# A change to a kernel

A Trainium2 kernel in raw Bass. Each change is traced through the code before it is run; then its result is given, and at the end why.

## The inputs

From the reference program:

~~~python
D_MODEL = 2048
BATCH = 1
SEQ = 256
DEPTH = 2
POOL_WIDTH = D_MODEL // 2
POOL_WINDOWS = (2, 4, 8, 16)
POOL_GROUP = POOL_WIDTH // len(POOL_WINDOWS)
HEAD_DIM = 128
N_HEADS = (D_MODEL - POOL_WIDTH) // HEAD_DIM
N_KV = 2
GROUP_SIZE = N_HEADS // N_KV
ATT_WIDTH = N_HEADS * HEAD_DIM
KV_WIDTH = N_KV * HEAD_DIM
CMP_LEN = 32
CMP_STRIDE = 16
SLC_LEN = 64
SLC_TOPK = 16
WIN = 512
Q_BLOCK = 128
SLC_Q_CHUNK = 32
D_FF = -(-8 * D_MODEL // (3 * 256)) * 256
IN_COLS = POOL_WIDTH + ATT_WIDTH + 6 * KV_WIDTH + 3 * N_HEADS
NORM_EPS = 1e-6
NEG_INF = -1e30
FORCE_BONUS = 1e3
kernel_name = "hymba_pool_nsa_alibi_adaln_block"
_drawn_inputs = setup_inputs
def setup_inputs(seed: int = 0) -> dict:
    key = jax.random.key(seed)
    ks = jax.random.split(key, 17)
    f32 = jnp.float32
    nrm = lambda k, shape, s: jax.random.normal(k, shape, f32) * s
    L = DEPTH
    return {
        "x": nrm(ks[0], (BATCH, SEQ, D_MODEL), 1.0),
        "c": nrm(ks[1], (BATCH, D_MODEL), 1.0),
        "w_ada": nrm(ks[2], (L, D_MODEL, 6 * D_MODEL), 0.5 * D_MODEL ** -0.5),
        "b_ada": nrm(ks[3], (L, 6 * D_MODEL), 0.02),
        "norm_g": 1.0 + nrm(ks[4], (L, 2, D_MODEL), 0.05),
        "w_in": nrm(ks[5], (L, D_MODEL, IN_COLS), D_MODEL ** -0.5),
        "q_gain": 1.0 + nrm(ks[6], (L, HEAD_DIM), 0.05),
        "k_gain": 1.0 + nrm(ks[7], (L, 3, HEAD_DIM), 0.05),
        "pe_cmp": nrm(ks[8], (L, 2, CMP_LEN, HEAD_DIM), 0.5),
        "w_cmp1": nrm(ks[9], (L, 2, CMP_LEN * HEAD_DIM, HEAD_DIM), (CMP_LEN * HEAD_DIM) ** -0.5),
        "w_cmp2": nrm(ks[10], (L, 2, HEAD_DIM, HEAD_DIM), HEAD_DIM ** -0.5),
        "w_pool": nrm(ks[11], (L, len(POOL_WINDOWS), POOL_GROUP, POOL_GROUP), POOL_GROUP ** -0.5),
        "pool_scale": 1.0 + nrm(ks[12], (L, POOL_WIDTH), 0.05),
        "w_out": nrm(ks[13], (L, D_MODEL, D_MODEL), D_MODEL ** -0.5),
        "w_gate_up": nrm(ks[14], (L, D_MODEL, 2 * D_FF), D_MODEL ** -0.5),
        "w_down": nrm(ks[15], (L, D_FF, D_MODEL), D_FF ** -0.5),
    }
def setup_inputs(seed=0):
    import zlib
    import numpy as np
    out = dict(_drawn_inputs(seed))
    spreads = {}
    factors = {'q_gain': 8.0, 'k_gain': 8.0, 'pool_scale': 4.175}
    for name, (base, spread) in spreads.items():
        noise = np.random.default_rng([zlib.crc32(name.encode()), seed]).standard_normal(out[name].shape)
        drawn = base * np.exp(spread * noise) if base else spread * noise
        out[name] = __import__('jax').numpy.asarray(drawn.astype(out[name].dtype))
    for name, factor in factors.items():
        out[name] = (out[name] * factor).astype(out[name].dtype)
    return out
~~~

## The kernel

This version passes the check below. Parts that the changes do not touch are left out, as marked.

~~~python
from collections import namedtuple
from contextlib import ExitStack
import numpy as np
import concourse.bass as bass
from concourse import mybir
ALU = mybir.AluOpType
ACT = mybir.ActivationFunctionType
F32 = mybir.dt.float32
F32R = mybir.dt.float32r
I32 = mybir.dt.int32
X = mybir.AxisListType.X
P = 128
D, T, DEPTH = 2048, 256, 2
TOKS = T // P
KT = D // P
POOL, HEADS, KV, DH = 1024, 8, 2, 128
REP = HEADS // KV
POOL_WINDOWS = (2, 4, 8, 16)
PG = POOL // len(POOL_WINDOWS)
CMP_LEN, CMP_STRIDE = 32, 16
# ... lines 21 to 30 left out
T_U0, T_POOL, T_PASS2, T_MLP = 26, (32, 37), 44, 52
# ... lines 32 to 41 left out
TILES = T_MLP + PARTS * PART_TILES + LAST_TILES
# ... lines 43 to 57 left out
NSTEP = 16
# ... lines 59 to 77 left out
S_USE = ordered(
    [(0, 0, "kv"), (13, 0, "logits"), (15, MID, "gates turned"), (28, MID, "q 1")]
    + [(STEP_PERIODS[n], SIDE, f"scores {n}") for n in range(NSTEP)]
    + [(STEP_PERIODS[4 * u + 4], MID, f"cmp probs {u}") for u in range(4)]
    + [(POOLED_AT[i], MID, f"pooled {i}") for i in range(4)])
M_USE = ordered(
    [(0, 0, "kv"), (14, 0, "hidden"), (24, SIDE, "hidden turned"), (25, MID, "cmp out"),
     (27, MID, "cmp scores 0"), (29, MID, "cmp scores 1")]
    + [(GATE_AT[n], MID, f"gate {n}") for n in range(2)])
A_USE = ordered(
# ... lines 88 to 90 left out
    + [(STEP_PERIODS[n + 1], SIDE, f"probs {n}") for n in range(NSTEP)]
    + [(MIX_AT[i], MID, f"mix {i}") for i in range(4)]
    + [(50 + j, 0, f"norm2 {j}") for j in range(0, 8, 2)])
B_USE = ordered(
    [(-9 + j, 0, f"norm1 {j}") for j in range(1, 8, 2)]
    + [(11, SIDE, "kv 0"), (14, SIDE, "kv 1"), (16, SIDE, "kv 2"), (24, SIDE, "q 0")]
    + [(STEP_PERIODS[4 * u + 2], SIDE, f"heads {u}") for u in range(4)]
    + [(50 + j, 0, f"norm2 {j}") for j in range(1, 8, 2)])
A_MLP, B_MLP = len(A_USE), len(B_USE)
# ... lines 100 to 104 left out
ADA_K = D // 2
# ... lines 106 to 115 left out
def ada_order():
    return [AdaHalf(g.layer, g.vec, g.first + f, a, i, a * g.n + f)
            for i, g in enumerate(ADA_GROUPS) for a in range(2) for f in range(g.n)]
ADA_GROUPS = ada_groups()
ADA = ada_order()
GROUP = 8
# ... lines 122 to 130 stand in the diff
    mlp = T_MLP + PART_TILES
    stages = [(0, ROOM[0], 12), (0, {t: 2 for t in range(T_MLP + 7, mlp)}, 4),
              (0, {t: 1 + ((t - mlp) % 3 == 2 or t - mlp in (3, 6)) for t in range(mlp, TILES - 1)}, 16),
              (1, ROOM[1], 4),
              (1, {T_MLP + j: 2 - (j >= 7 and j % 2) for j in range(3, PART_TILES)}, 4)]
    sums, q = {}, FIRST_HALVES
    for layer, room, groups in stages:
        end = q + groups * GROUP
        for t in sorted(room):
            n = min(room[t], end - q)
            if n:
                sums[layer, t] = range(q, q + n)
            q += n
        assert q == end, "no room"
# ... lines 145 to 168 stand in the diff
        if q == FIRST_HALVES - 1:
            last = {s: (0, b) for s, (_, b) in last.items()}
    return out
# ... lines 172 to 177 stand in the diff
SCALE_GROUPS = [g for g in ADA_GROUPS if g.vec in (SC1, SC2)]
GATE_GROUPS = [g for g in ADA_GROUPS if g.vec in (G1, G2)]
CV = {"pool_scale": 0, "q_gain": 8, "k_gain": 9, "pe": 12}
CV_N = 76
NV_GAIN = 6 * KT * DEPTH
# ... lines 183 to 187 left out
def constants():
# ... lines 189 to 195 left out
    cmp = k[:, K_CMP:K_SEEN].reshape(P, KV, TOKS, REP, NC)
    for g in range(KV):
        for q in range(TOKS):
            for r in range(REP):
# ... lines 200 to 206 left out
def pool_matrices():
    out = np.zeros((P, len(POOL_WINDOWS), 3 * P), np.float32)
    t = np.arange(T)
    for i, w in enumerate(POOL_WINDOWS):
        count = np.minimum(t + 1, w)
# ... lines 212 to 218 left out
        self.layer = self.part = None
# ... lines 220 to 226 left out
    def __init__(self, sem, per_layer, per_part=0, start=0):
        self.sem, self.per_layer, self.per_part, self.start = sem, per_layer, per_part, start
    def at(self, here, n):
        return here.value(n + self.start, self.per_layer, self.per_part)
class Bank:
    def __init__(self, tile, full, free):
        self.tile, self.full, self.free = tile, full, free
def build(nc, x_in, x_turned, stream, w_ada, vec, vec_all, c_row, const, gate_row, out):
    ctx = ExitStack()
    with ctx:
        def sb(name, shape, dt=F32):
            return ctx.enter_context(nc.sbuf_tensor(name, shape, dt))
        def count(name, per_layer=0, per_part=0, start=0):
            return Count(ctx.enter_context(nc.semaphore(name)), per_layer, per_part, start)
# ... lines 241 to 246 left out
        ada = [sb(f"ada{s}", [P, ADA_K]) for s in range(ADA_RING)]
# ... lines 248 to 254 left out
        bufb = sb("bufb", [P, 2, 512])
        uc = sb("uc", [P, 1024])
        kT = sb("kT", [P, 2, KV, T])
        val = sb("val", [P, TOKS, 2, KV * DH])
# ... lines 259 to 261 left out
        pcT = sb("pcT", [NC, REP * P])
        kcT = sb("kcT", [P, KV, 16])
        vcmp = sb("vcmp", [NC, KV, DH])
        hid = sb("hid", [P, 2, BLK])
        pc = sb("pc", [P, KV, TOKS * REP, NC])
# ... lines 267 to 269 left out
        ss, ss_win = sb("ss", [P, TOKS, 4]), sb("ss_win", [P, TOKS, 4])
        root, root_err = sb("root", [P, 8]), sb("root_err", [P, 8])
        m8, f8 = sb("m8", [P, 8]), sb("f8", [P, 8])
        nmax, sums, fac = sb("nmax", [P, 2, 2]), sb("sums", [P, 2, 2]), sb("fac", [P, 2, 2])
        ada_buf = [a[:] for a in ada]
        ada_buf += [qT[:, tok].rearrange("p h t -> p (h t)") for tok in range(TOKS)]
# ... lines 276 to 281 stand in the diff
        ps = [ctx.enter_context(nc.psum_tensor(f"ps{b}", [P, 512], F32)) for b in range(8)]
        a_uses, b_uses = A_MLP + PARTS * 3 + 2, B_MLP + PARTS * 3 + 2
        bank_s = Bank(ps[4], count("s_full", len(S_USE)), count("s_free", len(S_USE), 0, 1))
        bank_m = Bank(ps[7], count("m_full", len(M_USE)), count("m_free", len(M_USE), 0, 1))
        bank_a = Bank(ps[5], count("a_full", a_uses, 3), count("a_free", a_uses, 3, 1))
        bank_b = Bank(ps[6], count("b_full", b_uses, 3), count("b_free", b_uses, 3, 1))
        raw_landed = [count(f"raw_landed{s}", 4 * TILES, 4 * PART_TILES) for s in range(4)]
        raw_free = [count(f"raw_free{s}", TILES // 4, PART_TILES // 4) for s in range(4)]
# ... lines 290 to 296 stand in the diff
        lo_ready = count("lo_ready", HALVES, PART_HALVES)
        gemm_done = count("gemm_done", 2 * HALVES, 2 * PART_HALVES, 8)
        chunk_free = [count(f"chunk_free{b}", CHUNKS // 2, PART_CHUNKS // 2, 1) for b in range(4)]
        stage_ready = count("stage_ready", STAGES)
        rs_ready, norm_staged = count("rs_ready"), count("norm_staged", 16)
# ... lines 302 to 311 left out
        ada_summed = count("ada_summed")
# ... lines 313 to 316 left out
        exped, fac_ready, p_ready = count("exped", NSTEP), count("fac_ready", NSTEP), count("p_ready", NSTEP)
# ... lines 318 to 325 left out
        gate_part = (bufb[0:KT, 0, 0:P], pooledT[0:KT, 0, 0:P])
        def gate_last(layer, n):
            return max(q for q, h in enumerate(ADA) if (h.layer, h.vec) == (layer, (G1, G2)[n]))
# ... lines 329 to 335 left out
        def step_of(n):
            u = n // REP
# ... lines 338 to 341 left out
        def _(sp):
            sp.dma_start(nv[:], vec_all).then_inc(nv_landed.sem, 16)
            sp.dma_start(x[:].rearrange("p q d -> p (q d)"), x_turned).then_inc(turned_landed.sem, 16)
            sp.dma_start(k_sb[:], const).then_inc(first_landed.sem, 16)
            flat = stream.rearrange("l t p c -> (l t) p c")
            def load(n):
                s, cols = n % 4, tile_cols(n % TILES)
                if n in RAW_AFTER:
                    sp.wait_ge(ada_summed.sem, RAW_AFTER[n])
# ... lines 351 to 356 left out
                sp.dma_start(raw[s][:, 0:cols], flat[n, :, 0:cols]).then_inc(raw_landed[s].sem, 16)
            def spread_gate(layer, n):
# ... lines 359 to 361 left out
                if i == 0:
                    sp.wait_ge(ada_summed.sem, GATE_FREE)
# ... lines 364 to 369 left out
            for layer in range(DEPTH):
                for t in range(TILES):
                    if t not in DIRECT and layer * TILES + t + 4 < DEPTH * TILES:
                        load(layer * TILES + t + 4)
                    for d in FREED_LATE.get(t, ()):
# ... lines 375 to 387 left out
        def _(pool):
            for q, (s, _, before) in enumerate(ADA_SLOT[:FIRST_HALVES]):
                if before is not None:
                    pool.wait_ge(ada_summed.sem, before + 1)
                pool.dma_start(ada_buf[s], w_ada[q]).then_inc(ada_first[s].sem, 16)
            def load_ada(q):
                s, _, before = ADA_SLOT[q]
                if before is not None:
                    pool.wait_ge(ada_summed.sem, before + 1)
                pool.dma_start(ada_buf[s], w_ada[q]).then_inc(ada_landed[s].sem, 16)
            here = Place()
            for q in range(FIRST_HALVES, FIRST_HALVES + len(FIRST_RING)):
                load_ada(q)
            for layer in range(DEPTH):
                here.layer = layer
                for t in range(TILES):
# ... lines 404 to 422 stand in the diff
            def chunk(c):
                out = []
                for tok in range(TOKS):
                    b = chunk_bank(c, tok)
                    out.append((ps[b], chunk_free[b].sem, chunk_free[b].at(here, c // 2)))
                return out
            def window_chunk():
                return [(bank.tile, bank.free.sem, bank.free.at(here, uses["kv"]))
                        for bank, uses in ((bank_s, S_USE), (bank_m, M_USE))]
            def block_of(t, banks, rows, first, last, a, tok, within=None):
# ... lines 433 to 436 left out
                for k in range(2):
                    if k == 1 and within is not None:
# ... lines 439 to 442 left out
                    end = last and a == 1 and k == 1
# ... lines 444 to 452 left out
            def tile(t, banks, rows, first, last, between=None):
                for a in range(2):
                    split_ready(t, a)
                    for tok in range(TOKS):
                        block_of(t, banks, rows, first, last, a, tok)
                    if a == 0 and between is not None:
# ... lines 459 to 589 left out
            def stage_turn(bank, use, st, tok, n, stage=None):
                stage = bufb[:, tok] if stage is None else stage
                pe.wait_ge(bank.free.sem, bank.free.at(here, use))
                if st is not None:
                    pe.wait_ge(stage_ready.sem, stage_ready.at(here, st + 1))
# ... lines 595 to 610 left out
            def gate_logits():
                loaded(T_GL)
                pe.wait_ge(bank_s.free.sem, bank_s.free.at(here, S_USE["logits"]))
# ... lines 614 to 619 left out
                mm.then_inc(bank_s.full.sem, 1)
            def gates_turn():
                pe.wait_ge(bank_s.free.sem, bank_s.free.at(here, S_USE["gates turned"]))
# ... lines 623 to 625 left out
                mm.then_inc(bank_s.full.sem, 1)
# ... lines 627 to 659 left out
            def kcmp_turn():
                pe.wait_ge(bank_a.free.sem, bank_a.free.at(here, A_USE["kcmp"]))
                pe.wait_ge(stage_ready.sem, stage_ready.at(here, ST_KCMP + 1))
# ... lines 663 to 665 left out
            def cmp_scores(g):
                pe.wait_ge(bank_m.free.sem, bank_m.free.at(here, M_USE[f"cmp scores {g}"]))
                pe.wait_ge(bank_a.free.sem, bank_a.free.at(here, A_USE["kcmp"] + 1))
                pe.wait_ge(bank_a.free.sem, bank_a.free.at(here, A_USE[f"q {g}"] + 1))
                if g == 0:
                    pe.wait_ge(bank_b.free.sem, bank_b.free.at(here, B_USE["q 0"] + 1))
                else:
                    pe.wait_ge(bank_s.free.sem, bank_s.free.at(here, S_USE["q 1"] + 1))
# ... lines 674 to 679 left out
            def scores(n):
                u, g, q, h, nk = step_of(n)
                pe.wait_ge(bank_s.free.sem, bank_s.free.at(here, S_USE[f"scores {n}"]))
                if n == 0:
                    pe.wait_ge(bank_a.free.sem, bank_a.free.at(here, A_USE["q 0"] + 1))
                    pe.wait_ge(bank_b.free.sem, bank_b.free.at(here, B_USE["q 0"] + 1))
                pe.matmul(bank_s.tile[:, 0:2 * nk], qT[:, q, h, :], kT[:, :, g, 0:nk], start=True,
                          stop=True).then_inc(bank_s.full.sem, 1)
# ... lines 688 to 695 left out
            def cmp_probs_turn(u):
                g, q = u // TOKS, u % TOKS
                pe.wait_ge(bank_s.free.sem, bank_s.free.at(here, S_USE[f"cmp probs {u}"]))
# ... lines 699 to 701 left out
                mm.then_inc(bank_s.full.sem, 1)
            def head_out(n):
                u, g, q, h, nk = step_of(n)
                r = n % REP
                if r == 0:
                    pe.wait_ge(bank_b.free.sem, bank_b.free.at(here, B_USE[f"heads {u}"]))
# ... lines 708 to 715 left out
                if r == REP - 1:
                    pe.wait_ge(bank_s.free.sem, bank_s.free.at(here, S_USE[f"cmp probs {u}"] + 1))
                    pe.matmul(bank_b.tile[:], vcmp[:, g, :], pcT[:], start=False, stop=True)\
                        .then_inc(bank_b.full.sem, 1)
# ... lines 720 to 729 left out
            def pooled(i):
                pe.wait_ge(bank_s.free.sem, bank_s.free.at(here, S_USE[f"pooled {i}"]))
# ... lines 732 to 744 left out
                mm.then_inc(bank_s.full.sem, 1)
            def mix(i):
                pe.wait_ge(bank_a.free.sem, bank_a.free.at(here, A_USE[f"mix {i}"]))
                pe.wait_ge(bank_s.free.sem, bank_s.free.at(here, S_USE[f"pooled {i}"] + 1))
# ... lines 749 to 754 left out
            def gate_turn(t):
# ... lines 756 to 758 left out
                pe.wait_ge(ada_summed.sem, gate_last(here.layer, n) + 1)
# ... lines 760 to 783 left out
            def mlp_part(o, ups, groups, last=False):
# ... lines 785 to 789 left out
                def turn(k):
# ... lines 791 to 822 left out
            pe.sem_inc(bank_b.full.sem, 4)
            pe.sem_inc(bank_b.free.sem, 4)
# ... lines 825 to 833 left out
            for layer in range(DEPTH):
# ... lines 835 to 869 left out
                for n, tiles in enumerate(T_PASS1):
                    for i, t in enumerate(tiles):
# ... lines 872 to 875 left out
                        if n == 0 and i == 1:
                            for u in (0, 1):
                                pe.wait_ge(bank_b.free.sem, bank_b.free.at(here, B_USE[f"heads {u}"] + 1))
                        tile(t, chunk(C_PASS1 + n), a_rows(2 * i), i == 0, i == 1, lambda t=t: middle(t))
                for n in range(3):
                    for i in range(2):
# ... lines 882 to 886 left out
                        if n == 0 and i == 1:
                            for u in (2, 3):
                                pe.wait_ge(bank_b.free.sem, bank_b.free.at(here, B_USE[f"heads {u}"] + 1))
# ... lines 890 to 899 left out
        def _(act):
            here = Place()
            def split_hi(t, a):
# ... lines 903 to 905 left out
                if here.layer or h >= UNSPLIT + 4:
                    act.wait_ge(gemm_done.sem, gemm_done.at(here, freed(here.layer, h) if here.part is None else 2 * h - 6))
                act.activation(whi[h % 4][:].rearrange("p k c -> p (k c)"),
                               raw[t % 4][:, a * 1024:(a + 1) * 1024], ACT.Copy).then_inc(hi_ready.sem, 1)
# ... lines 910 to 930 left out
            def copy_window():
                for tok, bank in enumerate((bank_s, bank_m)):
# ... lines 933 to 938 left out
                    act.activation(val[:, tok, 1, :], bank.tile[:, 256:512], ACT.Copy).then_inc(bank.free.sem, 1)
            def take(bank, use, dst, src, scale=1.0):
                act.wait_ge(bank.full.sem, bank.full.at(here, use + 1))
                act.activation(dst, src, ACT.Copy, scale=scale).then_inc(bank.free.sem, 1)
            def norm(which, t0):
# ... lines 944 to 957 left out
                def modulate(j, i, src, cols):
                    k = 2 * j + i
                    return act.activation(bufa[:, j % 2, i * T + cols.start:i * T + cols.stop],
                                          src[:, i * T + cols.start:i * T + cols.stop],
                                          ACT.Identity, bias=mod[:, 2 * which - 2, k:k + 1],
                                          scale=mod[:, 2 * which - 1, k:k + 1])
# ... lines 964 to 973 left out
                for j in range(2):
                    act.wait_ge(early_turned.sem, 2 * meet + j + 1)
                    modulate(j, 0, bank_uses[j][0].tile, slice(0, P))
                    modulate(j, 1, bank_uses[j][0].tile, slice(0, P)).then_inc(early_scaled.sem, 1)
                    act.wait_ge(early_scaled.sem, 2 * meet + j + 1)
                    high(j, slice(0, P)).then_inc(early_hi.sem, 1)
# ... lines 980 to 985 left out
                for j in range(8):
                    bank, uses = bank_uses[j % 2]
                    use = uses[f"norm{which} {j}"]
                    cols = slice(P, T) if j < 2 else slice(0, T)
# ... lines 990 to 997 left out
                    modulate(j, 1, bank.tile, cols).then_inc(bank.free.sem, 1)
                    act.wait_ge(bank.free.sem, bank.free.at(here, use + 1))
                    high(j, cols).then_inc(norm_hi.sem, 1)
# ... lines 1001 to 1007 left out
            def first_norm():
                act.wait_ge(turned_landed.sem, 16)
# ... lines 1010 to 1014 left out
                for p in range(8):
                    act.wait_ge(first_staged.sem, p // 2 + 1)
                    act.wait_ge(scale_ready.sem, p + 1)
                    for k in (2 * p, 2 * p + 1):
                        act.activation(xT[:, k, :], xT[:, k, :], ACT.Identity, bias=mod[:, 0, k:k + 1],
                                       scale=mod[:, 1, k:k + 1]).then_inc(first_h.sem, 1)
# ... lines 1021 to 1038 left out
            def exp(n):
                u, g, q, h, nk = step_of(n)
                act.wait_ge(bank_s.free.sem, bank_s.free.at(here, S_USE[f"scores {n}"] + 1))
                for b in range(2):
                    row = bufa[:, n % 2, b * nk:(b + 1) * nk]
                    last = act.activation(row, row, ACT.Exp, scale=-1.0, bias=nmax[:, n % 2, b:b + 1],
                                          accum_out=sums[:, n % 2, b:b + 1])
                last.then_inc(exped.sem, 1)
            def weigh(n):
                nk = step_of(n)[4]
                act.wait_ge(fac_ready.sem, fac_ready.at(here, n + 1))
                for b in range(2):
                    row = bufa[:, n % 2, b * nk:(b + 1) * nk]
                    last = act.activation(row, row, ACT.Copy, scale=fac[:, n % 2, b:b + 1])
                last.then_inc(p_ready.sem, 1)
            def cmp_exp(g):
                act.wait_ge(cmp_biased.sem, cmp_biased.at(here, g + 1))
                row = pc[:, g].rearrange("p n c -> p (n c)")
                act.activation(row, row, ACT.Exp).then_inc(cmp_exped.sem, 1)
            def heads_to_rows(u):
                g, q = u // TOKS, u % TOKS
                act.wait_ge(bank_b.full.sem, bank_b.full.at(here, B_USE[f"heads {u}"] + 1))
# ... lines 1061 to 1063 left out
            def mixed(i):
# ... lines 1065 to 1067 left out
                for d in range(2):
                    k = 2 * i + d
                    last = act.activation(a_hi[:, k, :], bank_a.tile[:, d * T:(d + 1) * T], ACT.Copy,
                                          scale=cv[:, CV["pool_scale"] + k:CV["pool_scale"] + k + 1])
                last.then_inc(mix_hi.sem, 1)
            def period(t, nxt):
# ... lines 1074 to 1084 left out
                if t == 15:
                    act.wait_ge(bank_s.full.sem, bank_s.full.at(here, S_USE["logits"] + 1))
                    act.sem_inc(raw_free[T_GL % 4].sem, 1)
                    act.wait_ge(blocks_ready.sem, blocks_ready.at(here, 2))
                    act.activation(uc[:, 2 * P:4 * P], bank_s.tile[:, 0:T], ACT.Copy).then_inc(bank_s.free.sem, 1)
                    act.wait_ge(cv_landed.sem, cv_landed.at(here, 16))
                    take_keys(0)
                if t == 17:
                    act.wait_ge(bank_s.full.sem, bank_s.full.at(here, S_USE["gates turned"] + 1))
                    act.activation(gates[:].rearrange("p q h b -> p q (h b)"),
                                   bank_s.tile[:, 0:TOKS * BLK].rearrange("p (q n) -> p q n", q=TOKS)[:, :, 0:24],
                                   ACT.Exp, scale=-1.0).then_inc(bank_s.free.sem, 1)
                    take_keys(1)
                if t == 20:
                    copy_chunk(T_Q0[3], C_Q, lambda tok: bufb[:, tok, :],
# ... lines 1100 to 1106 left out
                if t == 24:
                    act.wait_ge(bank_m.full.sem, bank_m.full.at(here, M_USE["hidden turned"] + 1))
                    act.activation(hid[:].rearrange("p i n -> p (i n)"), bank_m.tile[:, 0:2 * BLK], ACT.Exp, scale=-1.0)\
                        .then_inc(hid_exp.sem, 1)
                    take_queries(0, ((bank_a, A_USE), (bank_b, B_USE)))
# ... lines 1112 to 1115 left out
                if t == 26:
                    copy_chunk(25, C_Q + 1, lambda tok: bufb[:, tok, :], lambda tok: uc[:, tok * 512:(tok + 1) * 512])
                    if here.layer == 0:
                        act.sem_inc(raw_free[T_Q1[3] % 4].sem, 1)
                if 1 <= m <= NSTEP:
# ... lines 1121 to 1130 left out
                if nxt is not None:
                    split_hi(nxt, 0)
                if 0 <= m < NSTEP:
                    exp(m)
                if nxt is not None:
                    split_hi(nxt, 1)
                if 0 <= m < NSTEP:
                    weigh(m)
# ... lines 1139 to 1144 stand in the diff
                if t == 29:
                    cmp_exp(1)
                for u in range(4):
                    if t == STEP_PERIODS[4 * u + 4]:
                        take(bank_s, S_USE[f"cmp probs {u}"], pcT[:], bank_s.tile[0:NC, :])
# ... lines 1150 to 1152 left out
                for i in range(4):
                    if t == POOLED_AT[i]:
                        take(bank_s, S_USE[f"pooled {i}"], pooledT[:].rearrange("p k t -> p (k t)"),
                             bank_s.tile[:])
                take_gate(t)
                if t in (46, 48, 50):
# ... lines 1159 to 1164 stand in the diff
                for g in range(KV):
                    act.activation(pooledT[0:NC, 0, g * DH:(g + 1) * DH], bank_m.tile[0:NC, g * DH:(g + 1) * DH],
                                   ACT.Square, accum_out=ss_win[0:NC, 0, g:g + 1])
                act.activation(pooledT[0:NC, 1, :], bank_m.tile[0:NC, 0:256], ACT.Copy)
                act.activation(vcmp[:].rearrange("p g d -> p (g d)"), bank_m.tile[0:NC, 256:512], ACT.Copy)\
                    .then_inc(bank_m.free.sem, 1)
            def take_keys(branch):
                for tok, (bank, uses) in enumerate(((bank_a, A_USE), (bank_b, B_USE))):
# ... lines 1173 to 1175 left out
            def take_queries(g, banks):
                for tok, (bank, uses) in enumerate(banks):
                    take(bank, uses[f"q {g}"], qT[:, tok, REP * g:REP * (g + 1), :],
                         bank.tile[:].rearrange("p (r t) -> p r t", r=REP), qgs[:, 0:1])
            def mlp_part(o, ups, groups, last):
                t0, c0 = T_MLP + o * PART_TILES, C_MLP + o * PART_CHUNKS
# ... lines 1182 to 1193 left out
                def rows(k):
                    bank, base = (bank_a, A_MLP) if k % 2 == 0 else (bank_b, B_MLP)
                    act.wait_ge(bank.full.sem, bank.full.at(here, base + 3 * o + k // 2 + 1))
                    act.activation(a_hi[:, 2 * k:2 * k + 2, :].rearrange("p k t -> p (k t)"), bank.tile[:],
                                   ACT.Copy).then_inc(ff_hi.sem, 1)
                for m in range(7 if o == 0 else 0, tiles - 1 if last else tiles):
# ... lines 1200 to 1202 left out
                    if last and m == tiles - 2:
# ... lines 1204 to 1237 left out
        def _(dve):
# ... lines 1239 to 1250 left out
            def ada_sums(halves):
                for q in halves:
                    layer, vec, f, a, group, place = ADA[q]
                    g = ADA_GROUPS[group]
                    s, n, _ = ADA_SLOT[q]
                    dve.wait_ge((ada_first if q < FIRST_HALVES else ada_landed)[s].sem, 16 * (n + 1))
                    if vec in (G1, G2):
                        n_gate = 2 * layer + (vec == G2)
                        if n_gate and f == 0 and a == 1:
                            before = divmod(n_gate - 1, 2)
                            dve.wait_ge(bank_m.full.sem, before[0] * len(M_USE) + M_USE[f"gate {before[1]}"] + 1)
# ... lines 1262 to 1270 left out
                    if q >= g.n:
                        dve.wait_ge(ada_summed.sem, q - g.n + 1)
                    dve.tensor_tensor_reduce(ada_buf[s], ada_buf[s], cond[:, a * ADA_K:(a + 1) * ADA_K], 1.0, start,
                                             ALU.mult, ALU.add, total).then_inc(ada_summed.sem, 1)
# ... lines 1275 to 1277 left out
                    if vec in (SC1, SC2):
                        b = NV_GAIN + (layer * 2 + (vec == SC2)) * KT + first
                        cols = mod[:, which, first:f + 1]
                        dve.wait_ge(ada_summed.sem, q + 1)
                        dve.scalar_tensor_tensor(cols, cols, 1.0, nv[:, b:b + g.n], ALU.add, ALU.mult)\
                            .then_inc(scale_ready.sem, 1)
            def rstd(v, width, done=None):
# ... lines 1285 to 1289 left out
                dve.tensor_scalar(v, v, 1.0 / width, EPS, ALU.mult, ALU.add).then_inc(dve_step.sem, 1)
                dve.wait_ge(dve_step.sem, step())
                inverse_root(v, y, e, done)
            def inverse_root(v, y, e, done):
# ... lines 1294 to 1303 left out
                last = dve.scalar_tensor_tensor(v, e, 5.0, y, ALU.add, ALU.mult)
                if done is not None:
                    last.then_inc(done.sem, 1)
# ... lines 1307 to 1320 left out
            def norm(which, t0):
# ... lines 1322 to 1329 left out
                def root_of(tok):
                    dve.wait_ge(squared.sem, squared.at(old, squares + tok + 1))
                    dve.scalar_tensor_tensor(rs[:, tok:tok + 1], ssq[:, tok, 3:4], 1.0 / D, part_mean[:, tok:tok + 1],
                                             ALU.mult, ALU.add).then_inc(dve_step.sem, 1)
# ... lines 1334 to 1339 left out
                def early_low(j):
                    dve.wait_ge(early_hi.sem, 2 * meet + j + 1)
                    low(j, slice(0, P)).then_inc(early_h.sem, 1)
# ... lines 1343 to 1347 left out
                dve.tensor_scalar(part_mean, part_mean, 1.0 / D, EPS, ALU.mult, ALU.add).then_inc(dve_step.sem, 1)
# ... lines 1349 to 1359 left out
                for j in range(8):
# ... lines 1361 to 1363 left out
                    low(j, slice(P, T) if j < 2 else slice(0, T)).then_inc(h_ready.sem, 1)
# ... lines 1365 to 1373 left out
            def first_norm():
# ... lines 1375 to 1378 left out
                def low(p):
                    dve.wait_ge(norm_hi.sem, p + 1)
                    pair = slice(2 * p, 2 * p + 2)
# ... lines 1382 to 1388 left out
                dve.tensor_scalar(root_row, bank_a.tile[:, 0:T], 1.0 / D, EPS, ALU.mult, ALU.add)\
# ... lines 1390 to 1403 left out
            def scale_heads(by, tok, rows, n):
                heads = rows.rearrange("p (n d) -> p n d", n=n)
                part = rows.shape[0]
                dve.tensor_tensor(heads, heads, by[0:part, tok, 0:n].unsqueeze(2).to_broadcast([part, n, DH]),
                                  ALU.mult).then_inc(stage_ready.sem, 1)
            def stage_rstd(c, n):
# ... lines 1410 to 1412 left out
                rstd(ss[:, :, 0:n], DH)
            def window_keys():
                dve.wait_ge(bank_s.free.sem, bank_s.free.at(here, S_USE["kv"] + 1))
                dve.wait_ge(bank_m.free.sem, bank_m.free.at(here, M_USE["kv"] + 1))
                rstd(ss_win[:, :, 0:KV], DH)
                for tok in range(TOKS):
# ... lines 1419 to 1424 stand in the diff
                for tok in range(TOKS):
                    scale_heads(ss, tok, bufb[:, tok, 0:n * DH], n)
            def blocks(i):
                if i == 0:
                    dve.wait_ge(bank_a.free.sem, bank_a.free.at(here, A_USE["kv 0"] + 1))
                    dve.wait_ge(bank_b.free.sem, bank_b.free.at(here, B_USE["kv 0"] + 1))
# ... lines 1431 to 1434 left out
                for a in range(2):
                    o = CV["pe"] + i * CMP_LEN + a * CMP_STRIDE
                    pe_cols = cv[:, o:o + CMP_STRIDE].unsqueeze(1).to_broadcast([P, NC, CMP_STRIDE])
                    for g in range(KV):
                        last = dve.tensor_tensor(dst[:, g, :, a * CMP_STRIDE:(a + 1) * CMP_STRIDE],
                                                 src[:, g, a:a + NC, :], pe_cols, ALU.add)
                last.then_inc(blocks_ready.sem, 1)
            def sigmoid_gates():
                dve.wait_ge(bank_s.free.sem, bank_s.free.at(here, S_USE["gates turned"] + 1))
# ... lines 1444 to 1448 left out
            def silu_hidden():
# ... lines 1450 to 1455 left out
                dve.tensor_tensor(rows, bank_m.tile[:, 0:2 * BLK], rows, ALU.mult).then_inc(bank_m.free.sem, 1)
            def take_cmp():
                rows = pooledT[0:NC, 1, :]
                dve.wait_ge(bank_m.free.sem, bank_m.free.at(here, M_USE["cmp out"] + 1))
                rstd(ss_win[0:NC, 0, 0:KV], DH)
                scale_heads(ss_win, 0, rows, KV)
            def cmp_bias(g):
                use = M_USE[f"cmp scores {g}"]
                n = TOKS * REP * NC
                row = pc[:, g].rearrange("p n c -> p (n c)")
# ... lines 1466 to 1471 left out
                dve.tensor_tensor(scored, scored, slopes.unsqueeze(1).unsqueeze(3).to_broadcast([P, TOKS, REP, NC]),
                                  ALU.mult).then_inc(dve_step.sem, 1)
# ... lines 1474 to 1493 left out
            def bias(n):
                u, g, q, h, nk = step_of(n)
                use = S_USE[f"scores {n}"]
                if n >= 2:
                    dve.wait_ge(bank_a.full.sem, bank_a.full.at(here, A_USE[f"probs {n - 2}"] + 1))
                dve.wait_ge(bank_s.full.sem, bank_s.full.at(here, use + 1))
                dist = k_sb[:, K_DIST + 2 * P - nk:K_DIST + 2 * P]
                for b in range(2):
                    last = dve.tensor_tensor_reduce(bufa[:, n % 2, b * nk:(b + 1) * nk],
                                                    bank_s.tile[:, b * nk:(b + 1) * nk], dist, -2.0 ** -(h + 1), 3e38,
                                                    ALU.add, ALU.min, nmax[:, n % 2, b:b + 1])
                last.then_inc(bank_s.free.sem, 1)
            def scale(n):
# ... lines 1507 to 1512 left out
                dve.tensor_tensor(fac[:, n % 2], fac[:, n % 2], gates[:, q, h, 1:3], ALU.mult)\
                    .then_inc(fac_ready.sem, 1)
            def heads_to_rows(u):
# ... lines 1516 to 1519 left out
                dve.tensor_tensor(lo[:, r0:r0 + 4, q * P:(q + 1) * P],
                                  bank_b.tile[:].rearrange("p (r t) -> p r t", r=REP),
                                  hi[:, r0:r0 + 4, q * P:(q + 1) * P].bitcast(F32), ALU.subtract)\
                    .then_inc(bank_b.free.sem, 1)
            def mixed(i):
                dve.wait_ge(mix_hi.sem, mix_hi.at(here, i + 1))
                for d in range(2):
                    k = 2 * i + d
                    last = dve.scalar_tensor_tensor(
                        a_lo[:, k, :], bank_a.tile[:, d * T:(d + 1) * T],
                        cv[:, CV["pool_scale"] + k:CV["pool_scale"] + k + 1],
                        a_hi[:, k, :].bitcast(F32), ALU.mult, ALU.subtract)
                last.then_inc(bank_a.free.sem, 1)
            def into_x(m, t, c, n, buf):
                if m in (0, 8):
                    dve.wait_ge(gate_landed.sem, 16 * (2 * here.layer + (m == 8) + 1))
# ... lines 1536 to 1543 stand in the diff
                        .then_inc(chunk_free[b].sem, 1)
                for tok in range(TOKS):
                    b = chunk_bank(c, tok)
                    dve.wait_ge(chunk_free[b].sem, chunk_free[b].at(here, c // 2 + 1))
                    xs = x[:, tok, n * 512:(n + 1) * 512]
                    dve.tensor_tensor(xs, xs, buf[:, tok, :], ALU.add).then_inc(x_updated.sem, 1)
            def conditioning(t):
                ada_sums(ADA_SUMS.get((here.layer, t), ()))
            def period(t, nxt):
                m = STEP_PERIODS.index(t) if t in STEP_PERIODS else -1
                if 0 <= m < NSTEP:
# ... lines 1555 to 1558 left out
                if nxt is not None:
# ... lines 1560 to 1564 left out
                if 0 <= m < NSTEP:
                    scale(m)
                if nxt is not None:
                    split_lo(nxt, 1)
                if t == 11:
                    dve.wait_ge(cv_landed.sem, cv_landed.at(here, 16))
                    dve.tensor_scalar(qgs[:], cv[:, CV["q_gain"]:CV["q_gain"] + 1], DH ** -0.5, None, ALU.mult)
                    stage_rstd(C_KV + 1, 2)
                    stage_scale(2)
# ... lines 1574 to 1579 left out
                if t == 20:
                    stage_rstd(C_Q, 4)
                    steepen(0)
                    stage_scale(4)
                if t == 24:
# ... lines 1585 to 1592 stand in the diff
                    cmp_bias(1)
                for i in range(4):
                    if t == MIX_AT[i]:
                        mixed(i)
                for n in range(4):
                    if t == (38, 40, 42, 44)[n]:
                        into_x(n, T_PASS1[n][1], C_PASS1 + n, n, bufb)
                if t in (46, 48, 50):
                    n = (t - 46) // 2
                    into_x(4 + n, T_PASS2 + 2 * n + 1, C_PASS2 + n, n, bufb)
# ... lines 1603 to 1606 left out
            def mlp_part(o, ups, groups, last):
                t0, c0 = T_MLP + o * PART_TILES, C_MLP + o * PART_CHUNKS
                tiles = 4 * (ups + groups)
                def times_up(k):
                    if k >= 2:
                        bank, base = (bank_a, A_MLP) if k % 2 == 0 else (bank_b, B_MLP)
                        dve.wait_ge(bank.full.sem, bank.full.at(here, base + 3 * o + (k - 2) // 2 + 1))
                    for tok in range(TOKS):
                        dve.wait_ge(silu_done.sem, silu_done.at(here, 12 * o + 2 * k + tok + 1))
                        b = chunk_bank(c0 + k, tok)
                        dve.tensor_tensor(bufb[:, k % 2, tok * 256:(tok + 1) * 256],
                                          bufa[:, k % 2, tok * 256:(tok + 1) * 256], ps[b][:, 256:512],
                                          ALU.mult).then_inc(chunk_free[b].sem, 1)
                def rows(k):
                    bank = bank_a if k % 2 == 0 else bank_b
# ... lines 1622 to 1627 left out
                for m in range(7 if o == 0 else 0, tiles - 1 if last else tiles):
# ... lines 1629 to 1631 left out
                    if last and m == tiles - 2:
# ... lines 1633 to 1705 left out
        for cols in pairs:
# ... lines 1707 to 1742 left out
~~~

## The check

Each version is built for the chip and then run in the instruction-level simulator with its race detector on. The run must end, and the outputs must be finite and agree with the reference within bounds. A version can fail by a data race, a semaphore race, a deadlock, NaN or inf, wrong values, a read of memory that it has not written, or a refusal by the build. The simulator fills memory that was never written with NaN and refuses most reads of bytes that still belong to an earlier tile.

## Change 1, to the kernel above

~~~diff
--- before.py
+++ after.py
@@ -122,9 +122,9 @@
 FIRST_HALVES = 8 * GROUP
 assert len(ADA) == 2 * 6 * KT * DEPTH
 ATT_SPLIT = [t for t in range(10, T_MLP) if t not in DIRECT]
-ROOM = ({10: 3, 11: 2, 12: 5, 15: 5, 17: 4, 18: 5, 20: 2, 22: 4, 24: 2, 25: 2, 26: 2, 27: 1, 28: 2, 29: 5, 30: 2,
-         31: 3, 33: 5, 34: 4, 35: 2, 36: 3, 38: 2, 39: 4, 40: 1, 41: 3, 42: 2, 43: 4, 45: 3, 47: 3, 49: 2} |
-        {T_MLP + j: n for j, n in ((1, 2), (2, 1), (3, 2), (4, 2), (5, 2))},
+ROOM = ({10: 3, 11: 2, 12: 5, 15: 5, 17: 4, 18: 4, 20: 2, 22: 4, 24: 2, 25: 2, 26: 2, 27: 1, 28: 3, 29: 4, 30: 3,
+         31: 4, 33: 4, 34: 4, 35: 3, 36: 4, 38: 1, 39: 5, 40: 1, 41: 3, 42: 1, 43: 4, 45: 2, 47: 2, 49: 2} |
+        {T_MLP + j: n for j, n in ((1, 2), (2, 2), (3, 2), (4, 2), (5, 2))},
         {4: 1, 5: 2, 6: 1, 7: 2, 8: 1, 9: 2, 10: 2, 11: 1, 12: 2, 15: 2, 17: 1, 18: 1, 20: 1, 22: 2, 24: 1, 26: 1, 27: 2,
          28: 2, 29: 2, 30: 2, 31: 1})
 def ada_schedule():
@@ -145,24 +145,28 @@
     assert q == len(ADA)
     return sums
 ADA_SUMS = ada_schedule()
-RING, FIRST_RING, LATE_RING = (0, 1, 2), (0, 1, 2, 9, 10), (3, 4, 5, 7, 0, 1, 2, 6, 8)
-FIRST_TO, LATE_FROM = 33, 45
+RING, LATE_RING, LATE_FROM = (0, 1, 2), (3, 4, 5, 7, 0, 1, 2, 6, 8), 45
+FIRST_RING = (0, 1, 2, 9, 10)
+EARLY_RINGS = ((25, FIRST_RING), (33, FIRST_RING + (11, 12, 13, 14)), (37, (0, 1, 2, 12, 14)), (44, (0, 1, 2, 7)))
 def ada_ring(layer, t):
-    if layer == 0 and t <= FIRST_TO:
-        return FIRST_RING
-    return LATE_RING if layer == 0 and t >= LATE_FROM else RING
+    if layer == 0 and t < LATE_FROM:
+        return next(ring for to, ring in EARLY_RINGS if t <= to)
+    return LATE_RING if layer == 0 else RING
 def ada_slots():
     last, out = {}, []
-    turn, of = 0, None
+    used, of = {}, ()
     rings = {q: ada_ring(layer, t) for (layer, t), qs in ADA_SUMS.items() for q in qs}
     for q in range(len(ADA)):
         if q < FIRST_HALVES:
             s = q % ADA_SLOTS
         else:
             if rings[q] is not of:
-                turn, of = 0, rings[q]
-            s = of[turn % len(of)]
-            turn += 1
+                for i, s in enumerate(rings[q]):
+                    if s not in of or rings[q] is LATE_RING:
+                        used[s] = q - 1 + (i + 1) / 16 - (2 * len(ADA) if rings[q] is LATE_RING else 0)
+                of = rings[q]
+            s = min(of, key=lambda s: used.get(s, -1))
+            used[s] = q
         n, before = last.get(s, (0, None))
         out.append((s, n, before))
         last[s] = (n + 1, q)
@@ -172,6 +176,10 @@
 ADA_SLOT = ada_slots()
 ADA_NEXT = {before: q for q, (_, _, before) in enumerate(ADA_SLOT)}
 GATE_FREE = max(q for q, (s, _, _) in enumerate(ADA_SLOT) if s in (9, 10)) + 1
+X_SLOTS = ((11, 13), (12, 14))
+X_FREE = [max(q for q, (s, _, _) in enumerate(ADA_SLOT) if s in slots) + 1 for slots in X_SLOTS]
+NEW_AT = {t: [q for q, (s, n, before) in enumerate(ADA_SLOT) if q >= FIRST_HALVES and before is None and s in slots]
+          for t, slots in ((26, (11, 12, 13, 14)), (38, (7,)), (43, (3, 4, 5)), (45, (6, 8)))}
 ADA_LATE = min(q for (layer, t), qs in ADA_SUMS.items() if layer == 0 and t >= LATE_FROM for q in qs)
 FREED_LATE = {12: (13, 14), 15: (16,), 18: (19,), 20: (21,), 24: (23,), 33: (32,), 38: (37,)}
 assert sorted(t for ts in FREED_LATE.values() for t in ts) == sorted(DIRECT)
@@ -276,6 +284,7 @@
         ada_buf += [kT[:].rearrange("p b g t -> p (b g t)"), val[:].rearrange("p q b d -> p (q b d)"), uc[:],
                     pT[:].rearrange("p a b -> p (a b)"), gate[:, 0:ADA_K], gate[:, ADA_K:D]]
         assert len(ada_buf) == ADA_SLOTS
+        ada_buf += [x[:, tok, h * ADA_K:(h + 1) * ADA_K] for tok in range(TOKS) for h in range(2)]
         xT = x[:].rearrange("p q d -> p (q d)").rearrange("p (k t) -> p k t", k=KT)
         ident = k_sb[:, K_ID:K_ID + P]
         ones = k_sb[:, K_ONE:K_ONE + P]
@@ -290,7 +299,8 @@
         ada_first = [count(f"ada_first{s}") for s in range(ADA_SLOTS)]
         ada_landed = {s: count(f"ada_landed{s}") for s in sorted({s for s, _, _ in ADA_SLOT[FIRST_HALVES:]})}
         first_landed = count("first_landed")
-        x_landed, turned_landed = count("x_landed"), count("turned_landed")
+        x_landed, turned_landed = [count(f"x_landed{h}") for h in range(2)], count("turned_landed")
+        root_ready = count("root_ready", 1)
         squares_summed, first_staged, first_h = count("squares_summed"), count("first_staged"), count("first_h")
         cv_landed, nv_landed = count("cv_landed", 16), count("nv_landed")
         hi_ready = count("hi_ready", HALVES, PART_HALVES)
@@ -404,19 +414,25 @@
                     if layer == 0 and t == T_U0:
                         pool.wait_ge(gemm_done.sem, gemm_done.start + 2 * UNSPLIT)
                         pool.wait_ge(h_ready.sem, 8)
-                        for tok in range(TOKS):
-                            pool.dma_start(x[:, tok, :], x_in[tok * P:(tok + 1) * P, :]).then_inc(x_landed.sem, 16)
+                    if layer == 0 and t == 38:
+                        pool.wait_ge(bank_s.full.sem, bank_s.full.at(here, S_USE["pooled 3"] + 1))
+                    if layer == 0 and t == 43:
+                        pool.wait_ge(bank_s.full.sem, bank_s.full.at(here, S_USE[f"scores {NSTEP - 1}"] + 1))
+                    if layer == 0 and t == 45:
+                        pool.wait_ge(bank_b.full.sem, bank_b.full.at(here, B_USE["heads 3"] + 1))
+                    if layer == 0:
+                        for q in NEW_AT.get(t, ()):
+                            load_ada(q)
+                    for h, at in enumerate((34, 38)):
+                        if layer == 0 and t == at:
+                            pool.wait_ge(ada_summed.sem, X_FREE[h])
+                            for tok in range(TOKS):
+                                cols = slice(h * ADA_K, (h + 1) * ADA_K)
+                                pool.dma_start(x[:, tok, cols], x_in[tok * P:(tok + 1) * P, cols])\
+                                    .then_inc(x_landed[h].sem, 16)
                     for q in ADA_SUMS.get((layer, t), ()):
                         if ADA_NEXT.get(q) is not None:
                             load_ada(ADA_NEXT[q])
-                    if layer == 0 and t == 43:
-                        pool.wait_ge(bank_s.full.sem, bank_s.full.at(here, S_USE[f"scores {NSTEP - 1}"] + 1))
-                        for i in range(4):
-                            load_ada(ADA_LATE + i)
-                    if layer == 0 and t == 45:
-                        pool.wait_ge(bank_b.full.sem, bank_b.full.at(here, B_USE["heads 3"] + 1))
-                        for i in (7, 8):
-                            load_ada(ADA_LATE + i)
         @block.tensor
         def _(pe):
             here = Place()
@@ -1139,6 +1155,7 @@
                 if t == 25:
                     take_cmp()
                 if t == 27:
+                    scale_queries()
                     cmp_exp(0)
                 if t == 28:
                     take_queries(1, ((bank_a, A_USE), (bank_s, S_USE)))
@@ -1159,6 +1176,13 @@
                     n = (t - 46) // 2
                     for tok in range(TOKS):
                         square(2 * n + tok, n, tok, 8 + 2 * n + tok + 1)
+            def scale_queries():
+                act.wait_ge(root_ready.sem, root_ready.at(here, 1))
+                for tok in range(TOKS):
+                    for i in range(REP):
+                        row = bufb[:, tok, i * DH:(i + 1) * DH]
+                        last = act.activation(row, row, ACT.Copy, scale=ss[:, tok, i:i + 1])
+                    last.then_inc(stage_ready.sem, 1)
             def take_cmp():
                 act.wait_ge(bank_m.full.sem, bank_m.full.at(here, M_USE["cmp out"] + 1))
                 act.sem_inc(raw_free[T_CMP2 % 4].sem, 1)
@@ -1419,6 +1443,9 @@
                     scale_heads(ss_win, tok, qT[:, tok, 4:6].rearrange("p h t -> p (h t)"), KV)
             def steepen(g):
                 by = k_sb[:, K_UP + REP * g:K_UP + REP * (g + 1)].unsqueeze(1).to_broadcast([P, TOKS, REP])
+                if g == 1:
+                    dve.tensor_tensor(ss[:], ss[:], by, ALU.mult).then_inc(root_ready.sem, 1)
+                    return
                 dve.tensor_tensor(ss[:], ss[:], by, ALU.mult).then_inc(dve_step.sem, 1)
                 dve.wait_ge(dve_step.sem, step())
             def stage_scale(n):
@@ -1536,8 +1563,8 @@
                 for tok in range(TOKS):
                     b = chunk_bank(c, tok)
                     dve.wait_ge(gemm_done.sem, gemm_done.at(here, 2 * half_of(t) + 2 + tok + 1))
-                    if m == 0 and tok == 0 and here.layer == 0:
-                        dve.wait_ge(x_landed.sem, 32)
+                    if m in (0, 2) and tok == 0 and here.layer == 0:
+                        dve.wait_ge(x_landed[m // 2].sem, 32)
                     if m > 0:
                         dve.wait_ge(x_updated.sem, x_updated.at(here, 2 * m - 1 + tok))
                     dve.tensor_tensor(buf[:, tok, :], ps[b][:], gate[:, n * 512:(n + 1) * 512], ALU.mult)\
@@ -1585,8 +1612,6 @@
                     silu_hidden()
                 if t == 25:
                     take_cmp()
-                if t == 27:
-                    stage_scale(4)
                 if t == 27:
                     cmp_bias(0)
                 if t == 29:
~~~

### Trace

1. The hunks, in order.
 - `ROOM[0]` moves sums between periods of layer 0.
 - `EARLY_RINGS` and `ada_slots` choose slots by least recent use, adding slots 11 to 14 and an early use of 7.
 - `X_SLOTS`, `X_FREE` and `NEW_AT` are new tables.
 - `ada_buf` gains four halves of `x`.
 - `x_landed` becomes two counts, and `root_ready` is added.
 - The pool queue issues `NEW_AT` loads, loads `x` by column halves at t=34 and t=38, and drops the explicit `ADA_LATE + i` loads.
 - ACT gains `scale_queries()` at t=27; `steepen(1)` signals `root_ready`; DVE drops `stage_scale(4)` at t=27.
 - `into_x` waits on `x_landed[0]` at m=0 and `x_landed[1]` at m=2.

2. Schedule total: does `assert q == end` still hold? The first stage needs 12 × 8 = 96 halves. The new entries run 3, 5, 10, 15, 19, 23, 25, 29, 31, 33, 35, 36, 39, 43, 46, 50, 54, 58, 61, 65, 66, 71, 72, 75, 76, 80, 82, 84, 86, and the MLP entries add 10, giving 96. It holds.

3. Starting at q=64, the periods hold: t=10 64–66; t=25 95–96; t=26 97–98; t=27 99; t=28 100–102; t=29 103–106; t=30 107–109; t=31 110–113; t=33 114–117; t=34 118–121; t=35 122–124; t=36 125–128; t=38 129; t=39 130–134; t=40 135; t=41 136–138; t=42 139; t=43 140–143; t=45 144–145; t=47 146–147.

4. Slots by hand. `FIRST_RING` cycles 0, 1, 2, 9, 10 from q=64, so 92 takes 9 and 96 takes 2. At q=97 the new slots get used values 96.375 to 96.5625. Hence 97→9, 98→10, 99→0, 100→1, 101→2, 102→11, 103→12, 104→13, 105→14, 106→9, then 111→11, 112→12, 113→13, 114→14, 115→9, 116→10, 117→0. With (0, 1, 2, 12, 14): 118→1, 119→2, 120→12, 121→14, 122→0, 125→12, 126→14, 128→1. With (0, 1, 2, 7): 129→2, 130→0, 131→1, 132→7, 133→2, 136→7, 140→7. The late ring gives 144→3, 145→4, 146→5, 147→7.

5. Slots 11 to 14: who owns `x` before them? `xT` is a view of `x`. At t=26 pool waits on `gemm_done` and `h_ready` ≥ 8 before the `NEW_AT` loads, which are q=102 to 105. Their `before` is None because `q % ADA_SLOTS` covers only 0 to 10 (3 ring, 2 `qT`, `kT`, `val`, `uc`, `pT`, 2 `gate`). First sum among them is 102 at t=28. This closes.

6. Releasing `x`: slots 11 and 13 hold tok 0 and tok 1 columns 0–1023, and slots 12 and 14 hold columns 1024–2047. `X_FREE[0]` = 113 + 1 = 114, `X_FREE[1]` = 126 + 1 = 127. Sum 113 lies in t=31 and 126 in t=36. Load 126 follows `before` = 121, issued at t=34. The waits at t=34 and t=38 can be met. Two DMAs of 16 each make 32, the full count, and the Trainium skill's DMA page states that only a full count means the data has landed. `into_x(2)` begins columns 1024. It closes.

7. Query scaling on ACT: `steepen(1)` signals `root_ready` after writing `ss`, and ACT waits for it before reading `ss[:, tok, i:i+1]`. Each `bufb` row is scaled in place, and the last op per token adds 1 to `stage_ready`, two in all as the two `scale_heads` calls did. The copy at t=26 wrote `bufb` on ACT earlier; the calls that order its squares before `ss` lie in left-out lines. The earlier `take_cmp` increment on DVE comes at t=25, before the t=26 or later steepening. No failure is shown.

8. Slot 7: who issues load 132? In `ada_slots`, `before` comes from `last`. During the first 64 halves slot 7 takes 7, 18, 29, 40, 51 and 62. At q=63 the code runs `last = {s: (0, b) for s, (_, b) in last.items()}`, which resets the count but keeps `b`. So q=132 is (7, 0, 62), with `before` = 62, not None.

9. `NEW_AT` selects with `q >= FIRST_HALVES and before is None and s in slots`. For t=38 and slot 7 the candidates are 132 (before 62), 136 (before 132), 140 and later ones; the list is empty. For t=43, q=144 on slot 3 has before 58, 145 on slot 4 has 59, 146 on slot 5 has 60; the list is empty. For t=45, slot 6 (q=151) has 61 and slot 8 (q=152) has 63; empty as well. Only t=26 has entries.

10. Could another path load 132? `ADA_NEXT[62]` = 132, but pool looks up `ADA_NEXT.get(q)` only for q in `ADA_SUMS`, and `ada_schedule` starts at `q = FIRST_HALVES`, 64. The opening `load_ada` loop runs over 64 to 68 only, and the loop over `ADA_SLOT[:FIRST_HALVES]` issues 0 to 63. The old code called `load_ada(ADA_LATE + i)` explicitly at t=43 and t=45; those calls are removed. Nothing issues 132.

11. Consequence. In t=39 DVE's `ada_sums` covers 130 to 134. For 132 it waits on `ada_landed[7]` ≥ 16 × (0 + 1), and no DMA ever increments that count before this wait. The next load on slot 7, q=136, is issued by pool only after `pool.wait_ge(ada_summed.sem, 133)`, which needs sum 132 to have finished. The two queues wait on each other. The wrong slot cannot fill the count, since slot 7's semaphore is separate.

12. Does anything certain fail earlier? The loads before t=39 all trace to `ADA_NEXT`, to `NEW_AT[26]` or to the opening loop: 129 on slot 2 follows 124, 130 on slot 0 follows 127, 131 on slot 1 follows 128. The hazards of steps 5 to 7 show no unordered access. The empty lists raise no assert, as `ADA_LATE` is merely left unused by the pool block.

13. Weighing: the missing load of half 132 holds on every schedule, and DVE stops in period 39 of layer 0. Residual doubt lies in left-out lines around the query scaling. The forecast is a hang.

Verdict before the run: it deadlocks (chance of passing: 3 in 100).

### Result

The version deadlocked.

~~~text
DeadlockException: Deadlock detected!
simulate(): machine quiescent with 21 timeline(s) still parked — deadlock:
  core 0 I-1089: parked on SemWait { wait: SyncWait { sync_type: semaphore, id: 178, ant_name: Some("ada_summed"), wait_mode: sem_ge_imm, wait_value: Some(133), wait_reg: None }, receive_overhead_ns: 8 }
  core 0 I-13212: parked on SemWait { wait: SyncWait { sync_type: semaphore, id: 101, ant_name: Some("s_free"), wait_mode: sem_ge_imm, wait_value: Some(26), wait_reg: None }, receive_overhead_ns: 8 }
  core 0 I-151: parked on SemWait { wait: SyncWait { sync_type: semaphore, id: 113, ant_name: Some("raw_free1"), wait_mode: sem_ge_imm, wait_value: Some(11), wait_reg: None }, receive_overhead_ns: 0 }
  core 0 I-16596: parked on SemWait { wait: SyncWait { sync_type: semaphore, id: 134, ant_name: Some("ada_landed7"), wait_mode: sem_ge_imm, wait_value: Some(16), wait_reg: None }, receive_overhead_ns: 11 }
[cut]
~~~

## Trying a fix

Steps 8 to 11 found it: half 132 is never issued. The wait on `ada_landed7` for 16 is its sum, and `ada_summed` for 133 guards load 136. `NEW_AT` must accept a `before` below `FIRST_HALVES`, which also restores step 9's first loads on slots 3, 4, 5, 6 and 8.

~~~diff
--- before.py
+++ after.py
@@ -179,5 +179,6 @@
 X_SLOTS = ((11, 13), (12, 14))
 X_FREE = [max(q for q, (s, _, _) in enumerate(ADA_SLOT) if s in slots) + 1 for slots in X_SLOTS]
-NEW_AT = {t: [q for q, (s, n, before) in enumerate(ADA_SLOT) if q >= FIRST_HALVES and before is None and s in slots]
+NEW_AT = {t: [q for q, (s, n, before) in enumerate(ADA_SLOT)
+              if q >= FIRST_HALVES and (before is None or before < FIRST_HALVES) and s in slots]
           for t, slots in ((26, (11, 12, 13, 14)), (38, (7,)), (43, (3, 4, 5)), (45, (6, 8)))}
 ADA_LATE = min(q for (layer, t), qs in ADA_SUMS.items() if layer == 0 and t >= LATE_FROM for q in qs)
~~~

The lists become 102 to 105, then 132, then 144 to 146, then 151 and 152. None is loaded twice, since `ADA_NEXT` is never looked up below 64. Pool had already passed its t=38 waits when it parked on 133, so those can be met. The risk is load 132 overwriting `uc` earlier than before, where left-out lines may still use it, and anything after period 39 that the hang hid. Chance of passing: 87 in 100.

The patched version passed the check.

The pass confirms that every awaited load is now issued and that the risk feared for `uc` did not show. It is one check in the simulator; the patched version was not run on a chip. The patch cures the fault: each load whose slot had an earlier sum still waits for the last one, and no overlap or part of the change is given up. The forecast's doubt about `uc` rested on left-out lines.

## Why change 1 failed

The deciding rule, that a wait for a count can end only if some instruction makes the increments, comes from the code and the message. Before the change, the explicit `load_ada(ADA_LATE + i)` calls at t=43 and t=45 picked the first late loads on those slots by index, whatever their `before`; `load_ada` used `before` only to choose the wait. A chip would hang too (not run): the Trainium skill's page on debugging hangs names unsatisfiable semaphore waits as a cause.

The trace in hindsight. The trace's forecast of a hang was right, and steps 8 to 11 decided it. Recounted, the 96 halves of the first stage, the periods, the slot table and `X_FREE` of 114 and 127 agree. Step 7 rested on left-out lines for what orders `bufb` and `ss`. The deadlock alone does not settle that doubt, but the patched version keeps that code and passed the check. The same pass covers steps 5 and 6, in the simulator only.

To carry over. When a change replaces explicit loads by a computed list, enumerate the list for every key and match each awaited load to one issuer. Check in particular whether a "no predecessor" test still holds when slot history carries over from an earlier phase.
